# A change to a kernel

A Trainium2 kernel in Tile. Each change is traced through the code before it is run; then its result is given, and at the end why.

## The inputs

From the reference program:

~~~python
D_MODEL = 1024
BATCH = 1
SEQ = 256
DEPTH = 2
EPS = 1e-6
ROPE_THETA = 10000.0
NEG_INF = -1e30
D_FF = 2816
N_BRANCH = 3
MIX_WIDTH = 512
MLA_HEADS = 8
MLA_Q_RANK = 256
MLA_KV_RANK = 128
MLA_NOPE = 64
MLA_ROPE = 32
MLA_V = 64
MLA_QK = MLA_NOPE + MLA_ROPE
ATTN_BLOCK_Q = 128
GDN_HEADS = 4
GDN_DK = 128
GDN_DV = 128
GDN_CONV = 4
GDN_CHUNK = 64
MOBA_HEADS = 8
MOBA_DH = 64
MOBA_BLOCK = 256
MOBA_TOPK = 3
MOBA_QCHUNK = 64
IN_SPLITS = (
    MLA_Q_RANK,
    MLA_KV_RANK,
    MLA_ROPE,
    GDN_HEADS * GDN_DK,
    GDN_HEADS * GDN_DK,
    GDN_HEADS * GDN_DV,
    GDN_HEADS,
    GDN_HEADS,
    GDN_HEADS * GDN_DV,
    3 * MOBA_HEADS * MOBA_DH,
    N_BRANCH * D_MODEL,
)
D_IN = sum(IN_SPLITS)
SC_GROUPS = 8
SC_WIDTH = 512
SC_WIDTH_CONV = 3
CF_GROUPS = 8
CF_WIDTH = 512
CF_WIDTH_CONV = 31
EV_IN = 3 * SC_WIDTH + 2 * CF_WIDTH
EV_OUT_IN = SC_WIDTH + CF_WIDTH
LRU_HEADS = 8
LRU_WIDTH = 512
LRU_BLOCK = LRU_WIDTH // LRU_HEADS
LRU_CONV = 4
LRU_C = 8.0
def setup_inputs(seed=0):
    out = dict(first_inputs(seed))
    for name, value in second_inputs(seed + 1).items():
        if name != "x":
            out[name + "_2"] = value
    return out
def setup_inputs(seed=0):
    import zlib
    import numpy as np
    out = dict(_drawn_inputs(seed))
    spreads = {}
    factors = {'ffa_norm': 2.938,
     'mla_cq_norm': 8.0,
     'mla_ckv_norm': 8.0,
     'mla_q_norm': 8.0,
     'mla_k_norm': 8.0,
     'gdn_out_norm': 4.845,
     'moba_q_norm': 8.0,
     'moba_k_norm': 8.0,
     'ffb_norm': 3.761,
     'ev_cf_conv_b_2': 20.542,
     'ev_cf_ln_g_2': 21.388,
     'ev_cf_ln_b_2': 64.0,
     'od_lru_conv_b_2': 200.0,
     'od_lru_ba_2': 200.0,
     'od_lru_bx_2': 200.0,
     'od_q_norm_g_2': 143.672,
     'od_k_norm_g_2': 154.743,
     'ffn_conv_b_2': 64.0,
     'mix_norm_g_2': 2.86,
     'ffn_norm_g_2': 8.0,
     'od_lru_wa_2': 47.504,
     'od_lru_wx_2': 29.104,
     'od_lru_lam_2': 48.304,
     'od_lru_conv_w_2': 8.0}
    for name, (base, spread) in spreads.items():
        noise = np.random.default_rng([zlib.crc32(name.encode()), seed]).standard_normal(out[name].shape)
        drawn = base * np.exp(spread * noise) if base else spread * noise
        out[name] = jnp.asarray(drawn.astype(out[name].dtype))
    for name, factor in factors.items():
        out[name] = (out[name] * factor).astype(out[name].dtype)
    return out
~~~

## The kernel

This version passes the check below. Parts that the changes do not touch are left out, as marked.

~~~python
from contextlib import ExitStack
import numpy as np
import concourse.bass as bass
import concourse.tile as tile
from concourse import mybir
from concourse._compat import with_exitstack
F32 = mybir.dt.float32
F32R = mybir.dt.float32r
I32 = mybir.dt.int32
AF = mybir.ActivationFunctionType
OP = mybir.AluOpType
AX = mybir.AxisListType.X
S, D, DFF = 256, 1024, 2816
KD, KF = D // 128, DFF // 128
EPS = 1e-6
NEG = -1e30
MAGIC = float(0x5F3759DF)
DILS = ((128, 1), (512, 4), (2048, 16))
DOWN_KT = (8, 7, 7)
WMAX = 2048
WPIECE = 1024
EV = [12, 2.0, 2.0]
RATIO = [2.0, 1.25, 1.2, 1.65, 0.75, 1.75, 1.1]
def _runs(*spans):
    return [[(c, c + 256)] for a, b in spans for c in range(a, b, 256)]
def _mixed(*starts):
    return [[(c, c + 256)] for c in starts]
_FF_IN = _mixed(*(o + c * 256 for c in range(11) for o in (0, DFF)))
_OUT = _runs((0, D))
def _rows(chunks, *kts):
    cuts = [(sum(kts[:i]), k) for i, k in enumerate(kts)]
    return [(c, cut) for c in chunks for cut in cuts]
STREAMS = {
# ... lines 34 to 51 left out
W_MOBA, W_GDN, W_Z, W_GATES = 2, 8, 14, 16
def _pack(w, chunks):
    layers, n = w.shape[0], w.shape[-1]
    w = w.reshape(layers, -1, 128, n)
    parts = []
    for l in range(layers):
        for pieces, (k0, kk) in chunks:
            v = np.concatenate([w[l, k0:k0 + kk, :, a:b] for a, b in pieces], axis=2)
            parts.append(v.transpose(1, 0, 2).reshape(-1))
    return np.concatenate(parts)
def _lay_out_params(inp):
    cols = []
    def chan(a):
        a = np.asarray(a).reshape(-1, 128)
        cols.append(a.T)
    def taps(a):
        k, c = a.shape
        cols.append(a.reshape(k, c // 128, 128).transpose(2, 1, 0).reshape(128, -1))
    def row(a):
        cols.append(np.broadcast_to(np.asarray(a).reshape(1, -1), (128, np.asarray(a).size)))
    def pad(a):
        c = np.zeros((128, 1), np.float32)
        c[:a.size, 0] = a
        cols.append(c)
    at = {}
    def put(name, f, a):
        at[name] = sum(c.shape[1] for c in cols)
        f(a)
# ... lines 80 to 82 left out
    for l in range(2):
# ... lines 84 to 88 left out
        for nm in ("moba_q_norm", "moba_k_norm", "gdn_a_log", "gdn_dt_bias"):
            put(f"{nm}{l}", row, inp[nm][l])
        put(f"gdn_conv{l}", taps, inp["gdn_conv"][l])
        put(f"gdn_out_norm{l}", chan, inp["gdn_out_norm"][l])
        put(f"mix2_norm{l}", chan, inp["mix_norm_g_2"][l])
        put(f"ffn_norm{l}", chan, inp["ffn_norm_g_2"][l])
        put(f"ffn_conv_w{l}", taps, inp["ffn_conv_w_2"][l])
        put(f"ffn_conv_b{l}", chan, inp["ffn_conv_b_2"][l])
    put("sc_conv", taps, inp["ev_sc_conv_w_2"][0])
    put("cf_conv", taps, inp["ev_cf_conv_w_2"][0])
    put("cf_b", chan, inp["ev_cf_conv_b_2"])
    put("ln_g", chan, inp["ev_cf_ln_g_2"])
    put("ln_b", chan, inp["ev_cf_ln_b_2"])
    put("lru_conv", taps, inp["od_lru_conv_w_2"][0])
    put("lru_conv_b", chan, inp["od_lru_conv_b_2"])
    put("lru_ba", chan, inp["od_lru_ba_2"])
# ... lines 105 to 109 left out
def _constants():
# ... lines 111 to 113 left out
    def put(name, a):
        at[name] = sum(c.shape[1] for c in cols)
        cols.append(np.asarray(a, f).reshape(128, -1))
    put("ident", np.eye(128))
    same = (i[:, None] // 64) == (i[None, :] // 64)
    put("U", same & (i[:, None] <= i[None, :]))
# ... lines 120 to 140 left out
def _all(gen):
    while True:
        try:
            next(gen)
        except StopIteration as e:
            return e.value
def _mix(main, fill, ratio):
    due = 0.0
    while True:
        try:
            next(main)
        except StopIteration as e:
            return e.value
        due += ratio
        while due >= 1:
            due -= 1
            next(fill, None)
def _weave(*gens):
    gens = list(gens)
    while gens:
        for g in list(gens):
            try:
                next(g)
            except StopIteration:
                gens.remove(g)
                continue
            yield
class _Net:
    def __init__(self, ctx, tc, w, x, params, consts, lru, out, pat, cat, np_, nc_):
# ... lines 170 to 172 left out
        P = lambda name, bufs, **kw: ctx.enter_context(tc.tile_pool(name=name, bufs=bufs, **kw))
# ... lines 174 to 182 left out
        self.P = self.keep.tile([128, self.n_params], F32, name="P")
        self.C = self.keep.tile([128, self.cat["dil0"]], F32, name="C")
    def par(self, name, n, off=0):
        a = self.pat[name] + off
        return self.P[:, a:a + n]
    def con(self, name, n, off=0):
        a = self.cat[name] + off
        return self.C[:, a:a + n]
    def ps(self, name="pm"):
        return self.misc.tile([128, 512], F32, tag="pm", name=name)
    def pa(self, name="pa"):
        return self.acc.tile([128, 512], F32, tag="pa", name=name)
    def chunk(self, name, i):
# ... lines 196 to 204 left out
        st = self.wst.tile([128, WMAX], F32, tag="st", name="st")
# ... lines 206 to 209 left out
        for k0 in range(0, kt, step):
# ... lines 211 to 213 left out
            hi = self.whl.tile([128, WPIECE], F32R, tag="whi", name="whi")
            lo = self.whl.tile([128, WPIECE], F32R, tag="wlo", name="wlo")
# ... lines 216 to 220 left out
    def mm3(self, out, a, b, start, stop, **kw):
        mm = self.nc.tensor.matmul
        mm(out, a[0], b[0], start=start, stop=False, **kw)
        mm(out, a[0], b[1], start=False, stop=False, **kw)
        mm(out, a[1], b[0], start=False, stop=stop, **kw)
    def split(self, hi, lo, src, scale=None):
        nc = self.nc
        if scale is None:
            nc.scalar.activation(hi, src, AF.Copy)
            nc.vector.tensor_tensor(lo, src, hi.bitcast(F32), op=OP.subtract)
        else:
            nc.scalar.activation(hi, src, AF.Copy, scale=scale)
            nc.vector.scalar_tensor_tensor(lo, src, scale, hi.bitcast(F32), op0=OP.mult, op1=OP.subtract)
    def rsqrt(self, v, n, name="rs"):
        nc = self.nc
        y = self.tiny.tile([128, n], F32, tag=f"y{n}", name=name)
        nh = self.tiny.tile([128, n], F32, tag=f"nh{n}", name=name + "h")
        t = self.tiny.tile([128, n], F32, tag=f"t{n}", name=name + "t")
# ... lines 239 to 247 left out
    def softplus(self, dst, x, n):
        nc = self.nc
        T = lambda nm: self.tiny.tile([128, n], F32, tag=f"sp{nm}{n}", name=nm)
# ... lines 251 to 263 left out
    def rows(self, cols, name):
        nc = self.nc
        p = self.ps("prow")
        for t in range(2):
            nc.tensor.matmul(p[:, t * 128:(t + 1) * 128], cols[:, t:t + 1].to_broadcast([128, 128]),
                             self.ident, start=True, stop=True)
        r = self.nrm.tile([128, S], F32, tag="R", bufs=2, name=name)
        nc.vector.tensor_copy(r, p[:, :S])
        return r
    def norm_begin(self, gain):
        self.xh = self.nrm.tile([128, KD, S], F32R, tag="xh", name="xh")
        self.xl = self.nrm.tile([128, KD, S], F32R, tag="xl", name="xl")
        self.sq = self.nrm.tile([128, S], F32, tag="sqacc", bufs=2, name="sqacc")
        self.gain = gain
    def norm_block(self, m):
        nc = self.nc
        xm = self.x[:, m, :]
        self.split(self.xh[:, m, :], self.xl[:, m, :], xm, self.gain[:, m:m + 1])
        if m == 0:
            nc.scalar.activation(self.sq, xm, AF.Square)
        else:
            q = self.tiny.tile([128, S], F32, tag="sqm", bufs=2, name="sqm")
            nc.scalar.activation(q, xm, AF.Square)
            nc.vector.tensor_tensor(self.sq, self.sq, q, op=OP.add)
    def stats(self):
        nc = self.nc
        p = self.ps("pst")
        for t in range(2):
            nc.tensor.matmul(p[:, t:t + 1], self.sq[:, t * 128:(t + 1) * 128], self.ones[:, 0:1],
                             start=True, stop=True)
        v = self.tiny.tile([128, 2], F32, tag="vms", name="vms")
        nc.vector.tensor_scalar(v, p[:, 0:2], 1.0 / D, EPS, op0=OP.mult, op1=OP.add)
        y = self.rsqrt(v, 2, "rx")
        self.rc = self.nrm.tile([128, 2], F32, tag="rc", bufs=2, name="rc")
        nc.vector.tensor_copy(self.rc, y)
        self.R = self.rows(self.rc, "R")
    def xs(self, k):
        return self.xh[:, k, :], self.xl[:, k, :]
    def gather_T(self, p, xs, pieces, first, last, col=0, blocks=2):
        for k0, kk, hi, lo in pieces:
            for b in range(blocks):
                c = slice(col + b * 128, col + (b + 1) * 128)
                for k in range(kk):
                    self.mm3(p[:, b * S:(b + 1) * S], (hi[:, k, c], lo[:, k, c]), xs(k0 + k),
                             first == k0 + k and b == 0, last == k0 + k, skip_group_check=True)
                yield
    def gather_nat(self, p, xs, pieces, first, last, cols):
        for k0, kk, hi, lo in pieces:
            for t in range(2):
                for k in range(kk):
                    x = [a[:, t * 128:(t + 1) * 128] for a in xs(k0 + k)]
                    self.mm3(p[:, t * cols:(t + 1) * cols], x, (hi[:, k, :], lo[:, k, :]),
                             first == k0 + k and t == 0, last == k0 + k, skip_group_check=True)
                yield
    def proj_T(self, name, i, nm="pp"):
        p = self.pa(nm)
        yield from self.gather_T(p, self.xs, self.chunk(name, i), 0, KD - 1)
        return p
    def proj_nat(self, name, i, cols, nm="pn"):
        p = self.pa(nm)
        yield from self.gather_nat(p, self.xs, self.chunk(name, i), 0, KD - 1, cols)
        return p
    def Rb(self, n=2, R=None):
        return (self.R if R is None else R).unsqueeze(1).to_broadcast([128, n, S])
    def residual(self, gain, name, layer, kts, xs, scale=None):
        if gain is not None:
            self.norm_begin(gain)
        R = self.R
        for c in range(4):
            p = self.pa("pr")
            k0 = 0
            for j, kk in enumerate(kts):
                pieces = self.chunk(name, (layer * 4 + c) * len(kts) + j)
                _all(self.gather_T(p, lambda k: xs(k0 + k), pieces, -k0, sum(kts) - 1 - k0))
                k0 += kk
            self.update(gain, c, p, R, scale)
    def update(self, gain, c, p, R=None, scale=None):
        nc = self.nc
        dst = self.out.rearrange("(k p) s -> p k s", p=128)
        for b in range(2):
# ... lines 344 to 347 left out
            else:
                t = self.dx.tile([128, S], F32, name="dx")
# ... lines 350 to 355 left out
    def start(self, gain, weights):
        nc = self.nc
        dma = nc.sync.dma_start
        self.x = self.keep.tile([128, KD, S], F32, name="x")
        self.ident = self.con("ident", 128)
        self.ones = self.keep.tile([128, 128], F32, name="ones")
# ... lines 362 to 375 left out
    def ffn(self, gate, up, down, layer, scale, gain, conv=None):
        nc = self.nc
        v2 = lambda a: a.rearrange("p (b s) -> p b s", b=2)
        with ExitStack() as ctx:
            big = ctx.enter_context(self.tc.tile_pool(name="ffg", bufs=1))
            wk = ctx.enter_context(self.tc.tile_pool(name="ffw", bufs=2))
            self.dx = wk
            gh = big.tile([128, KF, S], F32R, name="gh")
            gl = big.tile([128, KF, S], F32R, name="gl")
            for c in range(11):
# ... lines 386 to 389 left out
                z = wk.tile([128, 2, S + 2], F32, tag="z", name="z")
# ... lines 391 to 393 left out
                else:
# ... lines 395 to 397 left out
                    zz = wk.tile([128, 2, S], F32, tag="zc", name="zc")
                    for b in range(2):
                        m = 2 * c + b
                        W = lambda k: cw[:, 3 * m + k:3 * m + k + 1]
# ... lines 402 to 405 left out
                th = wk.tile([128, 2, S], F32, tag="th", name="th")
# ... lines 407 to 410 left out
                g = wk.tile([128, 2, S], F32, tag="g", name="g")
# ... lines 412 to 414 left out
    def attend_p(self, at, qT, kT, sc, nsc):
        nc = self.nc
        L = self.ps("pL")
        nc.tensor.matmul(L[:, 0:128], qT[:, 0:128], kT[:, 0:128], start=True, stop=True)
        nc.tensor.matmul(L[:, 128:384], qT[:, 128:256], kT, start=True, stop=True)
        pr = at.tile([128, 384], F32, tag="pr", bufs=3, name="pr")
        mx = self.tiny.tile([128, 2], F32, tag="mx", name="mx")
        sm = self.tiny.tile([128, 2], F32, tag="sm", name="sm")
# ... lines 423 to 436 left out
    def attend_o(self, at, pr, vs, oT):
        nc = self.nc
        pt = self.ps("pPT")
        for j in range(3):
            nc.tensor.transpose(pt[:, j * 128:(j + 1) * 128], pr[:, j * 128:(j + 1) * 128], self.ident)
        PT = at.tile([128, 384], F32, tag="PT", bufs=2, name="PT")
        nc.scalar.activation(PT, pt[:, :384], AF.Copy)
        yield
        nc.tensor.matmul(oT, vs[0], PT[:, 0:256], start=True, stop=False, skip_group_check=True)
        nc.tensor.matmul(oT[:, 128:256], vs[1], PT[:, 256:384], start=False, stop=True, skip_group_check=True)
        yield
# ... lines 448 to 451 left out
        def first(h):
            pr[h] = self.attend_p(at, *T[h // 2][h % 2], sc[:, h, :], nsc[:, h, :])
# ... lines 454 to 472 left out
    def rope(self, at, x, heads, d, tabs, t):
        nc = self.nc
        h = d // 2
        bc = lambda a: a[:, t, :].unsqueeze(1).to_broadcast([128, heads, d])
        m1, m2 = (self.work(at, heads * d).rearrange("p (h d) -> p h d", h=heads) for _ in range(2))
        nc.gpsimd.tensor_tensor(m1, x, bc(tabs[0]), op=OP.mult)
        nc.gpsimd.tensor_tensor(m2, x, bc(tabs[1]), op=OP.mult)
        nc.vector.tensor_tensor(x[:, :, 0:h], m1[:, :, 0:h], m2[:, :, h:d], op=OP.add)
        nc.vector.tensor_tensor(x[:, :, h:d], m1[:, :, h:d], m2[:, :, 0:h], op=OP.add)
    def rope_tables(self, pool, gain, d, name):
        out = []
        for nm in ("cos", "sin"):
            t = pool.tile([128, 2, d], F32, name=f"{name}{nm}")
            self.nc.gpsimd.tensor_tensor(t, self.con(f"{nm}{d}", 2 * d).rearrange("p (t d) -> p t d", t=2),
                                         gain.unsqueeze(1).to_broadcast([128, 2, d]), op=OP.mult)
            out.append(t)
        return out
    def mixer(self, l, gain):
        pool = lambda ctx, name, bufs, **kw: ctx.enter_context(
            self.tc.tile_pool(name=name, bufs=bufs, reuse_waits="tile", **kw))
        with ExitStack() as ctx:
            big = pool(ctx, "mxb", 1)
            mg = big.tile([128, KD, S], F32, name="mg")
# ... lines 496 to 498 left out
            with ExitStack() as c2:
                at = pool(c2, "mxa", 1)
                csb = self.mla_c(l, at)
                def fill():
                    got[1] = yield from self.gdn_conv(l, gy, at, 1)
                    got["scal"] = yield from self.gdn_gates(l, big, csb)
                    got["sz"] = yield from self.gdn_z(l, big, at)
                    got["gate0"] = []
                    for c in range(2):
                        yield from self.gates(l, big, got["gate0"], 0, c)
                    for i in (0, 2):
                        got[i] = yield from self.gdn_conv(l, gy, at, i)
                f = fill()
                with ExitStack() as c3:
                    aq = pool(c3, "mxq", 1, side="right")
                    q, k, v = (aq.tile([128, 2, n], F32, name=f"a{nm}") for nm, n in (("q", 768), ("k", 768), ("v", 1024)))
# ... lines 515 to 517 left out
                    z = [am.tile([128, 2, 512], F32, name=f"m{nm}") for nm in "qkv"]
# ... lines 519 to 523 left out
                def keys():
                    yield from f
                    yield from self.merge(l, big, mg, 0, got["gate0"], brs[0])
                    yield from _weave(prep(), self.gates(l, big, got["gate2"], 2, 0))
                def prep():
                    got["D"] = self.gdn_decay(gk, got["scal"])
                    got["keys"] = yield from self.gdn_keys(gk, at, got[1], got["D"][0])
# ... lines 531 to 534 left out
            with ExitStack() as c2:
# ... lines 536 to 538 left out
                tiles = lambda nm, n=512: [gp.tile([128, n], F32, name=f"{nm}{t}") for t in range(2)]
                out = (gp.tile([128, 2, 4, 256], F32, name="wq"), tiles("kbe"), tiles("kde"), tiles("vb"),
                       tiles("qkt", 256))
                us = tiles("us")
                def rest():
                    yield from self.gates(l, big, got["gate2"], 2, 1)
                    yield from self.merge(l, big, mg, 2, got["gate2"], brs[2])
                    got["gate1"] = []
                    for c in range(2):
                        yield from self.gates(l, big, got["gate1"], 1, c)
                rest = rest()
                with self.tc.manual_schedule(engines={mybir.EngineType.PE}):
                    with ExitStack() as c3:
                        wk = pool(c3, "mxh", 1)
                        side = self.gdn_rest(out, wk, got, scal, got["D"][1], kn, knT)
                        M = _mix(self.gdn_invert(pool(c3, "mxi", 2), A), _weave(side, rest), RATIO[4])
# ... lines 555 to 560 left out
            with ExitStack() as c2:
                mp = pool(c2, "mxm", 1)
                mh = mp.tile([128, KD, S], F32R, name="mh")
                ml = mp.tile([128, KD, S], F32R, name="ml")
                _all(self.merge(l, big, mg, 1, got["gate1"], brs[1], (mh, ml)))
                self.residual(gain, "w_out", l, (8,), lambda k: (mh[:, k, :], ml[:, k, :]))
    def gates(self, l, big, out, n, c):
        nc = self.nc
        th = big.tile([128, 4, S], F32, tag="gate", bufs=2, name="gate")
        for b in range(2):
            p = yield from self.proj_T("w_in", 28 * l + W_GATES + 4 * n + 2 * c + b, "pga")
            v = th[:, 2 * b:2 * b + 2, :]
            nc.vector.tensor_tensor(v, p.rearrange("p (b s) -> p b s", b=2), self.Rb(), op=OP.mult)
            nc.scalar.activation(v, v, AF.Tanh, scale=0.5)
        out.append(th)
# ... lines 576 to 596 left out
    def branch_out(self, big):
        return [big.tile([128, 4, S], F32R, tag=f"br{e}", bufs=2, name=f"br{e}") for e in "hl"]
    def mla_c(self, l, big):
        nc = self.nc
        csb = big.tile([128, 2, 424], F32, name="csb")
        ps = [_all(self.proj_nat("w_in", 28 * l + c, 212, "pc")) for c in range(2)]
        self.stats()
        for c in range(2):
            for t in range(2):
                nc.scalar.activation(csb[:, t, c * 212:(c + 1) * 212], ps[c][:, t * 212:(t + 1) * 212], AF.Copy,
                                     scale=self.rc[:, t:t + 1])
        return csb
    def work(self, at, n=512, name="work"):
        return at.tile([128, 512], F32, tag="work", bufs=3, name=name)[:, :n]
    def mla_qkv(self, l, at, tmp, csb, q, kn, kv):
        nc = self.nc
        ss = self.tiny.tile([128, 2, 2], F32, tag="ss4", name="ss4")
# ... lines 614 to 617 left out
        v = self.tiny.tile([128, 2, 2], F32, tag="v4", name="v4")
# ... lines 619 to 621 left out
        cn = tmp.tile([128, 2, 384], F32, name="cn")
# ... lines 623 to 627 left out
        ch = tmp.tile([128, 3, S], F32R, name="ch")
        cl = tmp.tile([128, 3, S], F32R, name="cl")
# ... lines 630 to 638 left out
        v2 = self.tiny.tile([128, 2, 16], F32, tag="v32", name="v32")
        sr = self.tiny.tile([128, 2], F32, tag="sr", name="sr")
# ... lines 641 to 684 left out
        gqk = at.tile([128, 1], F32, name="gqk")
# ... lines 686 to 689 left out
    def scales(self, at, r, s):
        nc = self.nc
        sc = at.tile([128, 8, 2], F32, tag="scl", bufs=2, name="scl")
        nsc = at.tile([128, 8, 2], F32, tag="nscl", bufs=2, name="nscl")
        rq = r[:, :, 0:8].rearrange("p t h -> p h t")
        nc.vector.tensor_scalar(sc, rq, s, None, op0=OP.mult)
        nc.vector.tensor_scalar(nsc, rq, -s, None, op0=OP.mult)
        return sc, nsc
    def mla_heads(self, at, q, kn, kv, gqk):
        nc = self.nc
        def qk(j):
            qT, kT = (at.tile([128, 2, S], F32, tag=f"{n}T", bufs=2, name=f"{n}T") for n in "qk")
            pq, pk = self.ps("pqT"), self.ps("pkT")
            for p, z in ((pq, q), (pk, kn)):
                for e in range(2):
                    h = 2 * j + e
                    for t in range(2):
                        nc.tensor.transpose(p[0:96, (2 * e + t) * 128:(2 * e + t + 1) * 128],
                                            z[:, t, h * 96:(h + 1) * 96], self.ident)
            nc.scalar.activation(qT[0:96], pq[0:96].rearrange("p (e s) -> p e s", e=2), AF.Copy, scale=gqk[0:96, 0:1])
            nc.vector.tensor_copy(kT[0:96], pk[0:96].rearrange("p (e s) -> p e s", e=2))
            return [(qT[0:96, e, :], kT[0:96, e, :]) for e in range(2)]
        return qk, lambda h, t: kv[:, t, h * 128 + 64:(h + 1) * 128]
    def nat_heads(self, dst, p, cols):
        for t in range(2):
            self.nc.scalar.activation(dst[:, t, :], p[:, t * cols:(t + 1) * cols], AF.Copy, scale=self.rc[:, t:t + 1])
    def moba_proj(self, l, z):
        for i in range(3):
            for c in range(2):
                p = yield from self.proj_nat("w_in", 28 * l + W_MOBA + 2 * i + c, 256, "pmq")
                self.nat_heads(z[i][:, :, c * 256:(c + 1) * 256], p, 256)
    def moba_qk(self, l, at, q, k):
# ... lines 722 to 724 left out
        ss = self.tiny.tile([128, 2, 16], F32, tag="v32", name="v32b")
# ... lines 726 to 738 left out
    def moba_heads(self, at, q, k, v):
        nc = self.nc
        def qk(j):
            T = at.tile([128, 2, S], F32, tag="qT", bufs=2, name="qkT")
            p = self.ps("pqkT")
            for i, z in enumerate((q, k)):
                for t in range(2):
                    nc.tensor.transpose(p[:, (2 * i + t) * 128:(2 * i + t + 1) * 128],
                                        z[:, t, j * 128:(j + 1) * 128], self.ident)
            nc.vector.tensor_copy(T, p.rearrange("p (e s) -> p e s", e=2))
            return [(T[64 * e:64 * e + 64, 0, :], T[64 * e:64 * e + 64, 1, :]) for e in range(2)]
        return qk, lambda h, t: v[:, t, h * 64:(h + 1) * 64]
    def gdn_gates(self, l, gp, csb):
        nc = self.nc
        T = lambda n, nm: gp.tile([128, 2, n], F32, name=nm)
# ... lines 754 to 763 left out
        gm = gp.tile([128, 2, 2, 4], F32, name="gm")
# ... lines 765 to 779 left out
        egl = gp.tile([128, 4, 4], F32, name="egl")
        nc.scalar.activation(egl.rearrange("p c h -> p (c h)"), p[:, 16:32], AF.Exp)
        return beta, g, gc, egc, egd, egl
    def gdn_decay(self, gp, scal):
# ... lines 784 to 788 left out
        Dt = gp.tile([128, 8, 64], F32, name="Dt")
        Dn = gp.tile([128, 8, 64], F32, name="Dn")
# ... lines 791 to 796 left out
        nc.scalar.activation(Dn, Dn, AF.Exp, scale=-1.0)
# ... lines 798 to 801 left out
    def gdn_conv(self, l, big, wk, i):
        nc = self.nc
        y = big.tile([128, 4, S], F32, name=f"gy{i}")
        for c in range(2):
            p = yield from self.proj_T("w_in", 28 * l + W_GDN + 2 * i + c, "pgd")
            z = wk.tile([128, 2, S + 3], F32, tag="gz", name="gz")
# ... lines 808 to 810 left out
            for b in range(2):
                m = 4 * i + 2 * c + b
                W = lambda k: self.par(f"gdn_conv{l}", 1, 4 * m + k)
# ... lines 814 to 817 left out
            th = wk.tile([128, 2, S], F32, tag="gth", name="gth")
# ... lines 819 to 821 left out
    def gdn_keys(self, gk, at, raw, Dn):
# ... lines 823 to 825 left out
        ss = self.tiny.tile([128, 8], F32, tag="ss8", name="ss8")
# ... lines 827 to 836 left out
        for t in range(2):
            kn.append(gk.tile([128, 512], F32, name=f"kn{t}"))
            nc.vector.tensor_tensor(h4(kn[t]), h4(ps[t]), bch(r[:, 4 * t:4 * t + 4]), op=OP.mult)
            yield
        for t in range(2):
            p = self.transposes("pgkT", lambda h: kn[t][:, h * 128:(h + 1) * 128])
            knT.append(gk.tile([128, 512], F32, name=f"knT{t}"))
            nc.scalar.activation(knT[t], p, AF.Copy)
            yield
        for t in range(2):
            p = self.ps("pA")
            self.inner(p, knT[t], knT[t])
            A.append(gk.tile([128, 256], F32, name=f"A{t}"))
# ... lines 850 to 853 left out
    def transposes(self, nm, src):
        p = self.ps(nm)
        for h in range(4):
            self.nc.tensor.transpose(p[:, h * 128:(h + 1) * 128], src(h), self.ident)
        return p
    def inner(self, p, a, b):
        for h in range(4):
            for c in range(2):
                s = slice(h * 128 + c * 64, h * 128 + c * 64 + 64)
                self.nc.tensor.matmul(p[64 * c:64 * c + 64, h * 64:h * 64 + 64], a[:, s], b[:, s],
                                      start=True, stop=True)
    def gdn_rest(self, out, wk, raw, scal, Dt, kn, knT):
# ... lines 866 to 870 left out
        W = lambda nm: wk.tile([128, 512], F32, tag="gw", bufs=2, name=nm)
        f = self.tiny.tile([128, 2, 2, 4], F32, tag="gf", name="gf")
        ss = self.tiny.tile([128, 8], F32, tag="ss8", name="ssq")
# ... lines 874 to 884 left out
        for t in range(2):
            qn.append(wk.tile([128, 512], F32, name=f"qn{t}"))
# ... lines 887 to 906 left out
        for t in range(2):
            p = self.transposes("pgqd", lambda h: qn[t][:, h * 128:(h + 1) * 128])
            nc.scalar.activation(wq[:, t, :, 64:192], h4(p), AF.Copy)
            yield
    def gdn_invert(self, wk, A):
# ... lines 912 to 915 left out
        W = lambda nm, **kw: wk.tile([128, 256], F32, tag=nm, name=nm, **kw)
        def blocks(out, lhsT, rhs):
            for h in range(4):
                for c in range(2):
                    s = slice(h * 64, h * 64 + 64)
                    nc.tensor.matmul(out[half(c), s], lhsT[half(c), s], rhs(h, c), start=True, stop=True)
        sub = lambda a: lambda h, c: a[half(c), h * 64:h * 64 + 64]
        ident = wk.tile([128, 64], F32, tag="eye", bufs=1, name="eye")
        for c in range(2):
            nc.gpsimd.tensor_copy(ident[half(c), :], self.ident[half(c), half(c)])
        def level(t, n):
            F = W(f"gF{t}")
            nc.gpsimd.tensor_tensor(h4(F), h4(A[t]), bcm(self.con(f"lev{n}", 64)), op=OP.mult)
            return F
        N, M, T2 = [None, None], [None, None], [None, None]
        F = [level(t, 0) for t in range(2)]
        for t in range(2):
            N[t], M[t] = W(f"gN{t}"), W(f"gM{t}")
            p = self.ps("pF1")
            blocks(p, F[t], lambda h, c: self.ident[half(c), half(c)])
            nc.gpsimd.tensor_tensor(h4(N[t]), bcm(ident), h4(F[t]), op=OP.subtract)
            nc.vector.tensor_tensor(h4(M[t]), bcm(ident), h4(p[:, :256]), op=OP.subtract)
            yield
        for n in range(1, 6):
            F = [level(t, n) for t in range(2)]
            for t in range(2):
                p = self.ps("pT2")
                blocks(p, F[t], sub(M[t]))
                T2[t] = W(f"gT2{t}", bufs=1)
                nc.scalar.activation(T2[t], p[:, :256], AF.Copy)
                yield
            for t in range(2):
# ... lines 948 to 960 left out
    def gdn_solve(self, out, us, M):
# ... lines 962 to 964 left out
        for t in range(2):
            for c in range(2):
# ... lines 967 to 970 left out
                nc.scalar.activation(wq[:, t, :, 192 * c:192 * c + 64],
                                     p[:, :256].rearrange("p (h s) -> p h s", h=4), AF.Copy)
            p = self.ps("pu")
            for h in range(4):
                for c in range(2):
                    nc.tensor.matmul(p[half(c), h * 128:(h + 1) * 128], M[t][half(c), h * 64:h * 64 + 64],
                                     vb[t][half(c), h * 128:(h + 1) * 128], start=True, stop=True)
            nc.scalar.activation(us[t], p, AF.Copy)
            yield
    def gdn_scan(self, big, wk, scal, out, us, sz):
# ... lines 981 to 986 left out
        W = lambda nm, **kw: wk.tile([128, 512], F32, tag=nm, name=nm, **kw)
# ... lines 988 to 990 left out
        def norm(on):
            junk = W("gj")
            nc.scalar.activation(junk, on, AF.Square)
            ss = self.tiny.tile([128, 4], F32, tag="sso", name="sso")
            nc.vector.reduce_sum(ss, h4(junk), axis=AX)
            nc.vector.tensor_scalar(ss, ss, 1.0 / 128, EPS, op0=OP.mult, op1=OP.add)
            r = self.rsqrt(ss, 4, "ro")
            nc.vector.tensor_tensor(h4(on), h4(on), bch(r), op=OP.mult)
            return on
        def finish(t, on):
            p4 = h4(self.transposes("pon", lambda h: on[:, h * 128:(h + 1) * 128]))
            og = h4(W("gj"))
            for i in range(2):
                nc.vector.tensor_tensor(og[:, :, half(i)], p4[:, :, half(1 - i)],
                                        sz[:, :, t * 128 + 64 * i:t * 128 + 64 * i + 64], op=OP.mult)
            self.split(oh[:, :, t * 128:(t + 1) * 128], ol[:, :, t * 128:(t + 1) * 128], og)
        for c in range(4):
# ... lines 1008 to 1033 left out
            for h in range(4):
                cc = slice(h * 128, (h + 1) * 128)
                mm(po[orow, cc], qkT[t][wr, h * 64:h * 64 + 64], vn[wr, cc],
                   start=(c == 0 and h == 0), stop=True, skip_group_check=True)
            nc.scalar.activation(on[orow, :], po[orow, :], AF.Copy)
            yield
            if c == 1:
                ons = [norm(on)]
            if c == 2:
                finish(0, ons[0])
                yield
        r = norm(on)
        for _ in range(4):
            yield
# ... lines 1048 to 1050 left out
    def gdn_z(self, l, big, wk):
        nc = self.nc
        sz = big.tile([128, 4, S], F32, name="sz")
        g = self.par(f"gdn_out_norm{l}", 1)
        for c in range(2):
            p = yield from self.proj_T("w_in", 28 * l + W_Z + c, "pz")
            v = sz[:, 2 * c:2 * c + 2, :]
            nc.vector.tensor_tensor(v, p.rearrange("p (b s) -> p b s", b=2), self.Rb(), op=OP.mult)
            th = wk.tile([128, 2, S], F32, tag="gth", name="zt")
# ... lines 1060 to 1063 left out
    def even(self, gain):
        nc = self.nc
        v2 = lambda a: a.rearrange("p (b s) -> p b s", b=2)
        taps, on_pe = 31, EV[0]
        with ExitStack() as ctx:
            big = ctx.enter_context(self.tc.tile_pool(name="evb", bufs=1))
            wk = ctx.enter_context(self.tc.tile_pool(name="evw", bufs=2))
            yh = big.tile([128, 8, S], F32R, name="yh")
            yl = big.tile([128, 8, S], F32R, name="yl")
            u = big.tile([128, 4, S + taps - 1], F32, name="u")
            nc.gpsimd.memset(u[:, :, 0:taps - 1], 0.0)
            cv = big.tile([128, 4, S], F32, name="cv")
            cw = big.tile([128, 4 * taps], F32, name="cw")
            nc.scalar.activation(cw, self.par("cf_conv", 4 * taps), AF.Copy, scale=0.5)
            CW = lambda b, k: cw[:, taps * b + k:taps * b + k + 1]
            def glu(c):
                p1 = yield from self.proj_T("ev_w_in_2", 6 + c, "pa")
                p = yield from self.proj_T("ev_w_in_2", 8 + c, "pg")
                if c == 0:
                    self.stats()
                a = wk.tile([128, 2, S], F32, tag="ua", name="ua")
                z = wk.tile([128, 2, S], F32, tag="z", name="z")
                nc.vector.tensor_tensor(z, v2(p), self.Rb(), op=OP.mult)
                nc.vector.tensor_tensor(a, v2(p1), self.Rb(), op=OP.mult)
                nc.scalar.activation(z, z, AF.Tanh, scale=0.5)
                nc.vector.scalar_tensor_tensor(u[:, 2 * c:2 * c + 2, taps - 1:], z, 1.0, a, op0=OP.add, op1=OP.mult)
            begun = []
            def conv_pe(b):
                p = self.ps("pcv")
                for k in range(on_pe):
                    dg = wk.tile([128, 128], F32, tag="dg", bufs=4, name="dg")
                    nc.scalar.activation(dg, self.ident, AF.Copy, scale=CW(b, k))
                    nc.tensor.matmul(p[:, :S], dg, u[:, b, k:k + S], start=(k == 0), stop=(k == on_pe - 1))
                    if k % 3 == 2:
                        yield
                nc.scalar.activation(cv[:, b, :], p[:, :S], AF.Identity, bias=self.par("cf_b", 1, b))
                begun.append(b)
                yield
            def conv_dve(b):
                while b + 1 not in begun:
                    yield
                for k in range(on_pe, taps):
                    for m in (b, b + 1):
                        nc.vector.scalar_tensor_tensor(cv[:, m, :], u[:, m, k:k + S], CW(m, k), cv[:, m, :],
                                                       op0=OP.mult, op1=OP.add)
                    yield
            def short(c):
                pc = yield from self.proj_T("ev_w_in_2", 2 + c, "pc")
                cx = wk.tile([128, 2, S + 2], F32, tag="cx", name="cx")
                nc.gpsimd.memset(cx[:, :, 0:2], 0.0)
                t1 = wk.tile([128, 2, S], F32, tag="t1", name="t1")
                nc.vector.tensor_tensor(t1, v2(pc), self.Rb(R=RR), op=OP.mult)
                px = yield from self.proj_T("ev_w_in_2", 4 + c, "px")
                nc.vector.tensor_tensor(cx[:, :, 2:], v2(px), t1, op=OP.mult)
                cs = wk.tile([128, 2, S], F32, tag="cs", name="cs")
                for b in range(2):
                    W = lambda k: self.par("sc_conv", 1, 3 * (2 * c + b) + k)
                    nc.scalar.activation(cs[:, b, :], cx[:, b, 2:], AF.Copy, scale=W(2))
                    for k in (1, 0):
                        nc.vector.scalar_tensor_tensor(cs[:, b, :], cx[:, b, k:k + S], W(k), cs[:, b, :],
                                                       op0=OP.mult, op1=OP.add)
                nc.gpsimd.tensor_tensor(cs, cs, self.Rb(), op=OP.mult)
                pb = yield from self.proj_T("ev_w_in_2", c, "pb")
                y = wk.tile([128, 2, S], F32, tag="y", name="y")
                nc.vector.tensor_tensor(y, v2(pb), cs, op=OP.mult)
                self.split(yh[:, 2 * c:2 * c + 2, :], yl[:, 2 * c:2 * c + 2, :], y)
            ys = lambda k: (yh[:, k, :], yl[:, k, :])
            ps = []
            def norm():
                pm = self.ps("pmean")
                for k in range(4):
                    nc.tensor.matmul(pm[:, :S], self.ones, cv[:, k, :], start=(k == 0), stop=(k == 3))
                mean = wk.tile([128, S], F32, tag="mean", name="mean")
                nc.scalar.activation(mean, pm[:, :S], AF.Copy, scale=1.0 / 512)
                nc.vector.tensor_tensor(cv, cv, mean.unsqueeze(1).to_broadcast([128, 4, S]), op=OP.subtract)
                yield
                sq = big.tile([128, 4, S], F32, name="sq")
                nc.scalar.activation(sq, cv, AF.Square)
                yield
                p = self.ps("pvar")
                for t in range(2):
                    for k in range(4):
                        nc.tensor.matmul(p[:, t:t + 1], sq[:, k, t * 128:(t + 1) * 128], self.ones[:, 0:1],
                                         start=(k == 0), stop=(k == 3))
                v = self.tiny.tile([128, 2], F32, tag="vms", name="vln")
                nc.vector.tensor_scalar(v, p[:, 0:2], 1.0 / 512, EPS, op0=OP.mult, op1=OP.add)
                r = self.rsqrt(v, 2, "rln")
                yield
                RL = self.rows(r, "RL")
                yield
                for b2 in range(2):
                    vv = cv[:, 2 * b2:2 * b2 + 2, :]
                    nc.vector.tensor_tensor(vv, vv, self.Rb(R=RL), op=OP.mult)
                    for b in range(2):
                        m = 2 * b2 + b
                        nc.vector.tensor_scalar(cv[:, m, :], cv[:, m, :], self.par("ln_g", 1, m),
                                                self.par("ln_b", 1, m), op0=OP.mult, op1=OP.add)
                    th = wk.tile([128, 2, S], F32, tag="th", name="th")
                    nc.scalar.activation(th, vv, AF.Tanh, scale=0.5)
                    nc.vector.scalar_tensor_tensor(th, th, 1.0, vv, op0=OP.add, op1=OP.mult)
                    self.split(yh[:, 4 + 2 * b2:6 + 2 * b2, :], yl[:, 4 + 2 * b2:6 + 2 * b2, :], th, 0.5)
                    yield
            def chain(*gens):
                for g in gens:
                    yield from g
            _all(glu(0))
            RR = big.tile([128, S], F32, name="RR")
            nc.vector.tensor_tensor(RR, self.R, self.R, op=OP.mult)
            fill = chain(_weave(chain(*(conv_pe(b) for b in range(4))), chain(conv_dve(0), conv_dve(2))), norm())
            _mix(chain(glu(1), short(0), short(1)), fill, EV[1])
            _all(fill)
            self.norm_begin(gain)
            for j, k0 in enumerate((4, 0)):
                for c in range(4):
                    if j == 0:
                        ps.append(self.pa("pr"))
                    _all(self.gather_T(ps[c], lambda k: ys(k0 + k), self.chunk("ev_w_out_2", 4 * j + c), -4 * j,
                                       7 - 4 * j))
                    if j == 1:
                        self.update(gain, c, ps[c])
    def odd(self, gain):
        nc = self.nc
        v2 = lambda a: a.rearrange("p (b s) -> p b s", b=2)
        with ExitStack() as ctx:
            big = ctx.enter_context(self.tc.tile_pool(name="odb", bufs=1))
            wk = ctx.enter_context(self.tc.tile_pool(name="odw", bufs=2))
            yh = big.tile([128, 6, S], F32R, name="yh")
            yl = big.tile([128, 6, S], F32R, name="yl")
            B = lambda nm: big.tile([128, 4, S], F32, name=nm)
            wa, wx = (big.tile([128, 4, 128], F32, name=nm) for nm in ("wa", "wx"))
# ... lines 1194 to 1198 left out
            dil = big.tile([128, 1152], F32, name="dil")
# ... lines 1200 to 1203 left out
            for c in range(2):
                p = ps[c]
                z = wk.tile([128, 2, S + 3], F32, tag="lz", name="lz")
                nc.gpsimd.memset(z[:, :, 0:3], 0.0)
                nc.vector.tensor_tensor(z[:, :, 3:], v2(p), self.Rb(), op=OP.mult)
                for b in range(2):
                    m = 2 * c + b
                    W = lambda k: self.par("lru_conv", 1, 4 * m + k)
                    nc.scalar.activation(xc[:, m, :], z[:, b, 3:], AF.Identity, scale=W(3),
                                         bias=self.par("lru_conv_b", 1, m))
                    for k in (2, 1, 0):
                        nc.vector.scalar_tensor_tensor(xc[:, m, :], z[:, b, k:k + S], W(k), xc[:, m, :],
                                                       op0=OP.mult, op1=OP.add)
            q, k, v = (big.tile([128, 3, 2, 256], F32, name=nm) for nm in "qkv")
            gqk = big.tile([128, 1], F32, name="gqk")
            nc.vector.scalar_tensor_tensor(gqk, self.par("od_q_norm_g_2", 1), 0.125, self.par("od_k_norm_g_2", 1),
                                           op0=OP.mult, op1=OP.mult)
            qT = big.tile([128, 3, 2, S], F32, name="qT")
            kT = big.tile([128, 3, 2, S], F32, name="kT")
            for i, z in enumerate((q, k, v)):
                for g in range(3):
# ... lines 1225 to 1229 left out
                    junk = wk.tile([128, 512], F32, tag="junk", name="junk")
                    jv = junk.rearrange("p (a d) -> p a d", d=64)
                    nc.scalar.activation(jv, zz, AF.Square)
                    ss = self.tiny.tile([128, 8], F32, tag="ss8", name="ssd")
# ... lines 1234 to 1238 left out
                    for j in range(2):
                        for t in range(2):
                            nc.tensor.transpose(p[:, (2 * j + t) * 128:(2 * j + t + 1) * 128],
                                                z[:, g, t, j * 128:(j + 1) * 128], self.ident)
                    if i == 0:
                        nc.scalar.activation(qT[:, g], v2(p), AF.Copy, scale=gqk[:, 0:1])
                    else:
                        nc.scalar.activation(kT[:, g], v2(p), AF.Copy)
            self.dil_attn(wk, dil, qT, kT, v, yh, yl)
            self.lru_core(big, wk, xc, wa, wx, yh, yl)
# ... lines 1249 to 1256 left out
    def dil_attn(self, wk, dil, qT, kT, v, yh, yl):
        nc = self.nc
        for j in range(2):
            po = self.ps("pdo")
            for e in range(2):
                h = 2 * j + e
                r = slice(64 * e, 64 * e + 64)
                pr = wk.tile([128, 1152], F32, tag="dpr", name="dpr")
                mx = self.tiny.tile([128, 4], F32, tag="dmx", name="dmx")
                sm = self.tiny.tile([128, 2], F32, tag="sm", name="dsm")
                Q = lambda g, t: qT[r, g, j, t * 128:(t + 1) * 128]
                L = self.ps("pdL0")
# ... lines 1269 to 1274 left out
                L = self.ps("pdL1")
# ... lines 1276 to 1278 left out
                L = self.ps("pdL2")
# ... lines 1280 to 1283 left out
                for t, c in enumerate((slice(0, 384), slice(384, 1152))):
                    nc.scalar.activation(pr[:, c], pr[:, c], AF.Exp, bias=mx[:, t:t + 1], accum_out=sm[:, t:t + 1])
                nc.vector.reciprocal(sm, sm)
                for t, c in enumerate((slice(0, 384), slice(384, 1152))):
                    nc.vector.tensor_scalar(pr[:, c], pr[:, c], sm[:, t:t + 1], None, op0=OP.mult)
                for g in range(3):
                    p = self.ps("pdPT")
                    srcs = (g * 128, 384 + g * 256, 384 + g * 256 + 128)
                    for n, s in enumerate(srcs):
                        nc.tensor.transpose(p[:, n * 128:(n + 1) * 128], pr[:, s:s + 128], self.ident)
                    PT = wk.tile([128, 384], F32, tag="dPT", bufs=3, name="dPT")
                    nc.scalar.activation(PT, p[:, :384], AF.Copy)
                    vs = [v[:, g, t, h * 64:(h + 1) * 64] for t in range(2)]
                    nc.tensor.matmul(po[r, 0:256], vs[0], PT[:, 0:256], start=(g == 0), stop=False,
# ... lines 1298 to 1301 left out
    def lru_core(self, big, wk, xc, wa, wx, yh, yl):
        nc = self.nc
        v2 = lambda a: a.rearrange("p (b s) -> p b s", b=2)
        B = lambda nm: big.tile([128, 4, S], F32, name=nm)
        sp = big.tile([128, 4], F32, name="spl")
        nl = big.tile([128, 4], F32, name="nl")
        nc.vector.tensor_scalar(nl, self.par("lru_lam", 4), -1.0, None, op0=OP.mult)
        self.softplus(sp, nl, 4)
        nc.vector.tensor_scalar(sp, sp, -8.0, None, op0=OP.mult)
        nb = big.tile([128, 8], F32, name="nb")
        nc.vector.tensor_scalar(nb[:, 0:4], self.par("lru_ba", 4), -1.0, None, op0=OP.mult)
        nc.vector.tensor_scalar(nb[:, 4:8], self.par("lru_bx", 4), 0.5, None, op0=OP.mult)
        a, bt, m2 = B("la"), B("lb"), B("lm")
        for c in range(2):
# ... lines 1316 to 1321 left out
            r = wk.tile([128, 2, S], F32, tag="lr", name="lr")
# ... lines 1323 to 1329 left out
            for b in range(2):
                m = 2 * c + b
                nc.scalar.activation(a[:, m, :], r[:, b, :], AF.Exp, scale=sp[:, m:m + 1])
                nc.scalar.activation(m2[:, m, :], r[:, b, :], AF.Tanh, scale=sp[:, m:m + 1])
                nc.scalar.activation(bt[:, m, :], pi[:, b * S:(b + 1) * S], AF.Tanh, scale=0.5, bias=nb[:, 4 + m:5 + m])
            sq = wk.tile([128, 2, S], F32, tag="lsq", name="lsq")
            nc.gpsimd.tensor_tensor(sq, a[:, v, :], a[:, v, :], op=OP.mult)
# ... lines 1337 to 1345 left out
        for c in range(2):
            p = _all(self.proj_T("od_w_in_2", 2 + c, "plg"))
            z = wk.tile([128, 2, S], F32, tag="lg", name="lg")
            u = wk.tile([128, 2, S], F32, tag="lu", name="lu")
            nc.vector.tensor_tensor(z, v2(p), self.Rb(), op=OP.mult)
            nc.gpsimd.tensor_tensor(u, z, z, op=OP.mult)
            nc.vector.tensor_scalar(u, u, 0.044715, 1.0, op0=OP.mult, op1=OP.add)
# ... lines 1353 to 1357 left out
    def run(self):
        G = lambda nm: self.par(nm, KD)
        def swiglu(nm, l, gain):
            w = lambda o: lambda c: (f"{nm}_w_in", 22 * l + 2 * c + o)
            self.ffn(w(0), w(1), f"{nm}_w_out", l, 0.5, gain)
        def conv_glu(l, gain):
            w = lambda nm: lambda c: (f"ffn_w_{nm}_2", 11 * l + c)
            self.ffn(w("gate"), w("up"), "ffn_w_down_2", l, 1.0, gain,
                     (self.par(f"ffn_conv_w{l}", 3 * KF), self.par(f"ffn_conv_b{l}", KF)))
# ... lines 1367 to 1375 left out
_OUT_SHAPE = (D, S)
def _emit(nc, shapes, n_params, n_consts, pat, cat, phases=None):
    def dram(name, shape, kind="ExternalInput"):
        return nc.dram_tensor(name, shape, F32, kind=kind).ap()
    w = {k: dram(f"in_{k}_dram", shapes[k]) for k in STREAMS}
    x = dram("in_x_dram", shapes["x"])
    params = dram("in_params_dram", (128, n_params))
    consts = dram("in_consts_dram", (128, n_consts))
    lru = [dram(f"in_{k}_dram", shapes[k]) for k in ("od_lru_wa_2", "od_lru_wx_2")]
    out = dram("out_0_dram", _OUT_SHAPE, "ExternalOutput")
    with tile.TileContext(nc) as tc, ExitStack() as ctx:
        net = _Net(ctx, tc, w, x, params, consts, lru, out, pat, cat, n_params, n_consts)
        (phases or _Net.run)(net)
def _prepare(inputs):
    inp = {k: np.asarray(v) for k, v in inputs.items()}
    arrays = {f"in_{k}_dram": _pack(inp[k], v) for k, v in STREAMS.items()}
    arrays["in_x_dram"] = np.ascontiguousarray(inp["x"][0].T)
    for k in ("od_lru_wa_2", "od_lru_wx_2"):
        arrays[f"in_{k}_dram"] = np.ascontiguousarray(inp[k])
    pat, params = _lay_out_params(inp)
    cat, consts = _constants()
    arrays["in_params_dram"] = np.ascontiguousarray(params)
    arrays["in_consts_dram"] = np.ascontiguousarray(consts)
    return arrays, pat, cat
def kernel(**inputs):
    import concourse.bacc as _bacc
    from concourse.bass_utils import run_bass_kernel_spmd as _run
    arrays, pat, cat = _prepare(inputs)
    shapes = {k[3:-5]: a.shape for k, a in arrays.items()}
    nc = _bacc.Bacc("TRN2", target_bir_lowering=False, num_devices=1)
    _emit(nc, shapes, arrays["in_params_dram"].shape[1], arrays["in_consts_dram"].shape[1], pat, cat)
    r = _run(nc, [arrays], core_ids=[0])
    return np.ascontiguousarray(r.results[0]["out_0_dram"].T)[None]
~~~

## The check

Each version is built for the chip and then run in the instruction-level simulator with its race detector on. The run must end, and the outputs must be finite and agree with the reference within bounds. A version can fail by a data race, a semaphore race, a deadlock, NaN or inf, wrong values, a read of memory that it has not written, or a refusal by the build. The simulator fills memory that was never written with NaN and refuses most reads of bytes that still belong to an earlier tile. Tile gives a tile its slot at its first write; tiles of one tag take their slots in the order in which the code first writes them, while other ready work may be reordered; a deadlock over slots is found when the kernel is built.

## Change 1, to the kernel above

~~~diff
--- before.py
+++ after.py
@@ -19,7 +19,7 @@
 DOWN_KT = (8, 7, 7)
 WMAX = 2048
 WPIECE = 1024
-EV = [12, 2.0, 2.0]
+EV = [10, 4.0]
 RATIO = [2.0, 1.25, 1.2, 1.65, 0.75, 1.75, 1.1]
 def _runs(*spans):
     return [[(c, c + 256)] for a, b in spans for c in range(a, b, 256)]
@@ -1075,6 +1075,7 @@
             cv = big.tile([128, 4, S], F32, name="cv")
             cw = big.tile([128, 4 * taps], F32, name="cw")
             nc.scalar.activation(cw, self.par("cf_conv", 4 * taps), AF.Copy, scale=0.5)
+            have = []
             CW = lambda b, k: cw[:, taps * b + k:taps * b + k + 1]
             def glu(c):
                 p1 = yield from self.proj_T("ev_w_in_2", 6 + c, "pa")
@@ -1087,26 +1088,36 @@
                 nc.vector.tensor_tensor(a, v2(p1), self.Rb(), op=OP.mult)
                 nc.scalar.activation(z, z, AF.Tanh, scale=0.5)
                 nc.vector.scalar_tensor_tensor(u[:, 2 * c:2 * c + 2, taps - 1:], z, 1.0, a, op0=OP.add, op1=OP.mult)
-            begun = []
+                have.append(2 * c)
+            pcv = {}
             def conv_pe(b):
+                while b not in have:
+                    yield
                 p = self.ps("pcv")
-                for k in range(on_pe):
-                    dg = wk.tile([128, 128], F32, tag="dg", bufs=4, name="dg")
-                    nc.scalar.activation(dg, self.ident, AF.Copy, scale=CW(b, k))
-                    nc.tensor.matmul(p[:, :S], dg, u[:, b, k:k + S], start=(k == 0), stop=(k == on_pe - 1))
-                    if k % 3 == 2:
-                        yield
-                nc.scalar.activation(cv[:, b, :], p[:, :S], AF.Identity, bias=self.par("cf_b", 1, b))
-                begun.append(b)
-                yield
+                for e in range(2):
+                    for k in range(on_pe):
+                        dg = wk.tile([128, 128], F32, tag="dg", bufs=4, name="dg")
+                        nc.scalar.activation(dg, self.ident, AF.Copy, scale=CW(b + e, k))
+                        nc.tensor.matmul(p[:, e * S:(e + 1) * S], dg, u[:, b + e, k:k + S], start=(k == 0),
+                                         stop=(k == on_pe - 1))
+                        if k % 3 == 2:
+                            yield
+                pcv[b] = p
             def conv_dve(b):
-                while b + 1 not in begun:
+                while b not in have:
                     yield
-                for k in range(on_pe, taps):
+                for m in (b, b + 1):
+                    nc.scalar.activation(cv[:, m, :], u[:, m, taps - 1:], AF.Identity, scale=CW(m, taps - 1),
+                                         bias=self.par("cf_b", 1, m))
+                for k in range(on_pe, taps - 1):
                     for m in (b, b + 1):
                         nc.vector.scalar_tensor_tensor(cv[:, m, :], u[:, m, k:k + S], CW(m, k), cv[:, m, :],
                                                        op0=OP.mult, op1=OP.add)
+                    if k % 2:
+                        yield
+                while b not in pcv:
                     yield
+                nc.vector.tensor_tensor(cv[:, b:b + 2, :], cv[:, b:b + 2, :], v2(pcv[b]), op=OP.add)
             def short(c):
                 pc = yield from self.proj_T("ev_w_in_2", 2 + c, "pc")
                 cx = wk.tile([128, 2, S + 2], F32, tag="cx", name="cx")
@@ -1169,7 +1180,7 @@
             _all(glu(0))
             RR = big.tile([128, S], F32, name="RR")
             nc.vector.tensor_tensor(RR, self.R, self.R, op=OP.mult)
-            fill = chain(_weave(chain(*(conv_pe(b) for b in range(4))), chain(conv_dve(0), conv_dve(2))), norm())
+            fill = chain(_weave(*(chain(conv(0), conv(2)) for conv in (conv_pe, conv_dve))), norm())
             _mix(chain(glu(1), short(0), short(1)), fill, EV[1])
             _all(fill)
             self.norm_begin(gain)
~~~

### Trace

1. The hunks in order.
 - `EV = [10, 4.0]`: `on_pe` goes from 12 to 10, the `_mix` ratio from 2.0 to 4.0, and the list loses its third entry.
 - `have = []` is a Python list, filled by `glu` with `2 * c`.
 - `conv_pe(b)` now handles blocks b and b+1 in one "pm" PSUM tile, columns 0:256 and 256:512, and stores the tile in `pcv[b]`. The evacuation to `cv` on ScalarE is removed.
 - `conv_dve(b)` starts `cv` with tap 30 plus bias on ScalarE, runs taps 10 to 29 on VectorE, then adds `v2(pcv[b])`.
 - `fill` weaves `chain(conv_pe(0), conv_pe(2))` with `chain(conv_dve(0), conv_dve(2))`, then `norm()`.

2. Does the shorter `EV` break an index? The printed uses are `taps, on_pe = 31, EV[0]` and `_mix(..., EV[1])`. Both exist in a list of two. No printed line reads `EV[2]`. The body of `even` is printed throughout; other methods have lines left out, and no claim is made about those.

3. Is every tap applied once? PE runs `range(10)`, that is k = 0..9. VectorE runs `range(10, 30)`, k = 10..29. ScalarE applies `CW(m, 30)` to `u[:, m, 30:]`. `u` is S + 30 = 286 columns wide, so this slice is 30:286, 256 columns, equal to `u[:, m, k:k+S]` at k = 30. The sum is 10 + 20 + 1 = 31. The bias `par("cf_b", 1, m)` enters once per block, through `bias`, for m = 0, 1, 2, 3; the old ScalarE line that added it is gone. `cw` still carries the 0.5 that offsets the `(tanh + 1) * a` of `glu`. The Trainium skill's ScalarE page gives `func(scale * in + bias)` with per-partition pointer operands, so the new ACTIVATE is legal and computes the wanted seed.

4. Two groups share one bank: what does the second `start` do? For e = 0 the ten matmuls write columns 0:256 with `start` at k = 0 and `stop` at k = 9. Only then does e = 1 begin, at columns 256:512, with `start` again. The Trainium skill's PSUM page says that the first matmul of a group clears the bits over the whole 2 KiB bank but not the data. A loss would need another e = 0 matmul after that clear. The loop `for e in range(2)` is outside `for k`, and the yields inside it do not let another generator write this tile. Matmuls complete in program order on TensorE, but could Tile reorder the groups? Both write the same tile, and Tile's tracking keeps TensorE instructions within one bank in queue order. Columns 0:256 therefore keep a finished sum. The group size is 256 fp32 columns, within the bank, and 512 x 4 = 2048 bytes fill it exactly.

5. Who writes `u` before the reads? `_all(glu(0))` runs before `fill` starts; it traces the write of `u[:, 0:2, 30:]` and appends 0. The memset covers columns 0:30 of all four blocks. For b = 2, `glu(1)` is the first part of main. With ratio 4.0 the fill would run ahead of it: taking four yields per projection (the piece count in `chunk` is left out), 8 main steps give about 32 fill steps, while `conv_pe(0)` has six yields, at k = 2, 5, 8 for each e. `conv_pe(2)` is thus reached while `u[:, 2:4]` is unwritten. The line `while b not in have: yield` holds it, and `have.append(2 * c)` follows the `u` write in `glu`. `conv_dve(2)` has the same guard, before its first ACTIVATE. The instructions are traced write first, so Tile records the dependency.

6. Can the Python loops spin forever? `while b not in pcv` in `conv_dve(0)`: first trip, weave steps `conv_pe(0)` and then `conv_dve(0)`. `conv_dve` yields at odd k, 11 to 29, ten yields; `conv_pe(0)` reaches `pcv[0] = p` on its seventh step, before the check. For b = 2 both start after `have` holds 2, and `conv_pe(2)` is stepped on every weave round. `_mix` advances main regardless of fill, so `glu(1)` always finishes; `_all(fill)` runs after main. The spins end.

7. Is there a slot deadlock over "pm"? `pcv[0]` lives until the VectorE add in `conv_dve(0)`, while `conv_pe(2)` opens a second tile. The buffer count in `__init__` is left out. `mla_heads` writes both `pq` and `pk` before either copy in the code, but that alone does not show two slots, since `pk` could wait for the copy of `pq`. Main uses only "pa" here, since `stats` runs only at c == 0. Even if `pcv[2]` had to follow `pcv[0]`'s release, that release needs the add, which needs `u[:, 0:2]`, taps 0..9 of b = 0 and the VectorE chain; none of these needs `pcv[2]`. The `dg` ring of four is written by ScalarE and drained by matmuls in the same order, and the Identity writes of `cv` 0 and 1 are traced after only three `dg` tiles. No cycle appears.

8. The final add: `cv[:, b:b+2, :]` is [128, 2, 256] and `v2(pcv[b])` is [128, 2, 256]. One PSUM input and one SBUF input on VectorE respects the PSUM page's limit of one PSUM tensor. The output is SBUF, aligned with `in0` element for element. Concurrent PE work is on a different tile and so a different bank; within `pcv[b]` the add depends on all 20 matmuls, because it reads both halves.

9. Do later readers of `cv` see it complete? `chain(_weave(...), norm())` starts `norm` only when both chains are exhausted, so both adds are traced before the `pmean` matmuls. The generator expression with `conv` is unpacked by `*` at once, so each chain binds its own function.

10. Does the higher ratio move `norm` into `short` harmfully? With the same four-yield estimate, `norm` may start during `short(0)`. It takes `RL` from tag "R", `bufs=2`, beside the live `self.R`, without reassigning `self.R`; `short` uses `self.Rb()` and `RR` unchanged. `norm` writes `yh` blocks 4 to 7 and `short` blocks 0 to 3. Tags `mean` and `th` have no user in `short`. That movement stays harmless.

11. No fault was found on any followed path. The riskiest new access is the read of `u[:, 2:4]` by the faster fill, closed by `while b not in have` in both generators; next is the shared bank, closed by the e loop outside the k loop. Space does not grow. The forecast is that the version passes, with small doubt left for lines not printed.

Verdict before the run: it passes the check (chance of passing: 91 in 100).

### Result

The version passed the check.

## Why change 1 passed

A near version read memory that it had not written, or went out of bounds:

~~~text
RuntimeError: Attempt to read data for sbuf tensor u_16871 (id: 1948) accessed memory that's potentially conflicting with
  - gh_14718 (line 383, 
~~~

From that version to this one:

~~~diff
--- before.py
+++ after.py
@@ -1076,4 +1076,5 @@
             cw = big.tile([128, 4 * taps], F32, name="cw")
             nc.scalar.activation(cw, self.par("cf_conv", 4 * taps), AF.Copy, scale=0.5)
+            have = []
             CW = lambda b, k: cw[:, taps * b + k:taps * b + k + 1]
             def glu(c):
@@ -1088,6 +1089,9 @@
                 nc.scalar.activation(z, z, AF.Tanh, scale=0.5)
                 nc.vector.scalar_tensor_tensor(u[:, 2 * c:2 * c + 2, taps - 1:], z, 1.0, a, op0=OP.add, op1=OP.mult)
+                have.append(2 * c)
             pcv = {}
             def conv_pe(b):
+                while b not in have:
+                    yield
                 p = self.ps("pcv")
                 for e in range(2):
@@ -1101,4 +1105,6 @@
                 pcv[b] = p
             def conv_dve(b):
+                while b not in have:
+                    yield
                 for m in (b, b + 1):
                     nc.scalar.activation(cv[:, m, :], u[:, m, taps - 1:], AF.Identity, scale=CW(m, taps - 1),
~~~

The easiest break was the faster fill reading `u` before `glu(1)` wrote it. Main is `chain(glu(1), short(0), short(1))`, and `_mix` with `EV[1]` = 4.0 steps the fill four times per main step, so `conv_pe(2)` and `conv_dve(2)` can be reached while `u[:, 2:4, taps - 1:]` has no traced write. Tile takes dependencies from the order in which the code traces accesses; a read traced before its write gets no edge to it.

What keeps it right is `while b not in have: yield` at the head of both generators, with `have.append(2 * c)` run after the `scalar_tensor_tensor` that fills `u` is traced.

The near version differs only in lacking `have` and the two waits. Its message names a read of `u` meeting bytes that may still belong to `gh`, a tile of `ffn`. The memset writes only columns 0:30 of `u`; the other columns of a block are unwritten until `glu` fills that block. Likely the refused read is one of blocks 2 and 3, since `_all(glu(0))` finishes blocks 0 and 1 before the fill starts; the message names no instruction. The deciding rule, that bytes of an earlier tile may not be read, comes from the check and the message; the order of tracing comes from the code.

On a chip. No chip run of this version is shown, and a pass in the simulator leaves that open.

The trace in hindsight. The forecast was right. Step 5 decided it: it found the fill overtaking `glu(1)` and closed it with `have`. Recounted for step 6, `conv_pe(0)` has three yields per half, at k = 2, 5, 8, and reaches `pcv[0] = p` on its seventh step; `conv_dve(0)` has ten yields, at odd k = 11 to 29, and so meets its check later. Step 5's fill count rested on an estimate of pieces, as `chunk` is left out, and step 7's slot count on `__init__`, also left out; the pass settles the slot doubt for the build and the read of `u` in the simulator.

To carry over. When a change makes a filler generator run faster against the generator that produces its input, check that each read is traced after the write of those very blocks, by a flag set after the write.
